# Separating semaphore waits from the two-head matmuls on the tensor engine and from the clears of M_t on the pool engine

A Trainium2 kernel in raw Bass, reviewed for correctness before it was run.

## The reference

~~~python
import jax, jax.numpy as jnp
from jax import lax
import numpy as np
D_MODEL = 2048
BATCH = 1
SEQ = 512
DEPTH = 1
D_MIX = D_MODEL
HEAD_DIM = 64
RWKV_WIDTH = D_MIX // 2
FOX_WIDTH = D_MIX - RWKV_WIDTH
RWKV_HEADS = RWKV_WIDTH // HEAD_DIM
FOX_HEADS = FOX_WIDTH // HEAD_DIM
DECAY_LORA = max(32, int(round(1.8 * D_MODEL ** 0.5 / 32)) * 32)
ICLR_LORA = max(32, int(round(1.8 * D_MODEL ** 0.5 / 32)) * 32)
GATE_LORA = max(32, int(round(0.6 * D_MODEL ** 0.8 / 32)) * 32)
RWKV_COLS = 3 * RWKV_WIDTH + DECAY_LORA + ICLR_LORA + GATE_LORA
FOX_COLS = 3 * FOX_WIDTH + FOX_HEADS
N_IN = RWKV_COLS + FOX_COLS
D_FF = -(-(8 * D_MODEL) // (3 * 256)) * 256
PLE_DIM = 256
BLOCK_Q = 128
RMS_EPS = 1e-6
GN_EPS = 64e-5
kernel_name = "rwkv7_fox_hybrid_layer"
def rmsnorm(x, g, eps=RMS_EPS):
    xf = x.astype(jnp.float32)
    y = xf * lax.rsqrt(jnp.mean(xf * xf, axis=-1, keepdims=True) + eps)
    return (y * g.astype(jnp.float32)).astype(x.dtype)
def token_shift(u):
    return jnp.pad(u, ((0, 0), (1, 0), (0, 0)))[:, :-1]
def rwkv7_scan(r, w, k, v, kk, a):
    b, s, h, n = r.shape
    seq_first = lambda t: jnp.swapaxes(t, 0, 1)
    def step(state, inp):
        r_t, w_t, k_t, v_t, kk_t, a_t = inp
        sa = jnp.einsum('bhvk,bhk->bhv', state, -kk_t)
        state = (state * w_t[:, :, None, :]
                 + sa[..., None] * (kk_t * a_t)[:, :, None, :]
                 + v_t[..., None] * k_t[:, :, None, :])
        y_t = jnp.einsum('bhvk,bhk->bhv', state, r_t)
        return state, y_t
    state0 = jnp.zeros((b, h, n, n), jnp.float32)
    _, y = lax.scan(step, state0, tuple(seq_first(t) for t in (r, w, k, v, kk, a)))
    return seq_first(y)
def rwkv7_mix(u, mu, w0, w2, a0, a2, g2, k_k, k_a, r_k, lnx_g, lnx_b):
    b, s, _ = u.shape
    u = (u + (token_shift(u) - u) * mu).astype(jnp.float32)
    r, k, v, xw, xa, xg = jnp.split(
        u, np.cumsum([RWKV_WIDTH, RWKV_WIDTH, RWKV_WIDTH, DECAY_LORA, ICLR_LORA]).tolist(), axis=-1)
    w_log = -jax.nn.softplus(-(w0 + jnp.tanh(xw) @ w2)) - 0.5
    decay = jnp.exp(-jnp.exp(w_log))
    a = jax.nn.sigmoid(a0 + xa @ a2)
    g = jax.nn.sigmoid(xg) @ g2
    heads = lambda t: t.reshape(b, s, RWKV_HEADS, HEAD_DIM)
    kk = heads(k * k_k)
    kk = kk / jnp.maximum(jnp.linalg.norm(kk, axis=-1, keepdims=True), 1e-12)
    k = k * (1.0 + (a - 1.0) * k_a)
    rh, kh, vh = heads(r), heads(k), heads(v)
    y = rwkv7_scan(rh, heads(decay), kh, vh, kk, heads(a))
    mean = jnp.mean(y, axis=-1, keepdims=True)
    var = jnp.mean(jnp.square(y - mean), axis=-1, keepdims=True)
    y = ((y - mean) * lax.rsqrt(var + GN_EPS)).reshape(b, s, RWKV_WIDTH) * lnx_g + lnx_b
    bonus = jnp.sum(rh * kh * r_k, axis=-1, keepdims=True) * vh
    y = (y + bonus.reshape(b, s, RWKV_WIDTH)) * g
    return y
def fox_mix(u, q_norm_g, k_norm_g, fgate_b):
    b, s, _ = u.shape
    q, k, v, f_raw = jnp.split(u, [FOX_WIDTH, 2 * FOX_WIDTH, 3 * FOX_WIDTH], axis=-1)
    heads = lambda t: t.reshape(b, s, FOX_HEADS, HEAD_DIM).astype(jnp.float32)
    q = rmsnorm(heads(q), q_norm_g)
    k = rmsnorm(heads(k), k_norm_g)
    v = heads(v)
    log_f = jax.nn.log_sigmoid(f_raw.astype(jnp.float32) + fgate_b)
    c = jnp.cumsum(log_f, axis=1).transpose(0, 2, 1)
    scale = HEAD_DIM ** -0.5
    outs = []
    for blk in range(s // BLOCK_Q):
        s0, s1 = blk * BLOCK_Q, (blk + 1) * BLOCK_Q
        scores = jnp.einsum('bqhd,bkhd->bhqk', q[:, s0:s1], k[:, :s1]) * scale
        bias = c[:, :, s0:s1, None] - c[:, :, None, :s1]
        causal = jnp.arange(s1)[None, :] <= (s0 + jnp.arange(BLOCK_Q))[:, None]
        scores = jnp.where(causal, scores + bias, -jnp.inf)
        probs = jax.nn.softmax(scores, axis=-1)
        outs.append(jnp.einsum('bhqk,bkhd->bqhd', probs, v[:, :s1]))
    return jnp.concatenate(outs, axis=1).reshape(b, s, FOX_WIDTH)
def setup_inputs(seed: int = 0) -> dict:
    key = jax.random.key(seed)
    ks = jax.random.split(key, 32)
    nrm = lambda k, shape, sc: jax.random.normal(k, shape, jnp.float32) * sc
    uni = lambda k, shape, lo, hi: jax.random.uniform(k, shape, jnp.float32, lo, hi)
    L = DEPTH
    return {
        "x": nrm(ks[0], (BATCH, SEQ, D_MODEL), 1.0),
        "p": nrm(ks[1], (DEPTH, BATCH, SEQ, PLE_DIM), 1.0),
        "attn_norm_g": 1.0 + nrm(ks[2], (L, D_MODEL), 0.02),
        "w_in": nrm(ks[3], (L, D_MODEL, N_IN), D_MODEL ** -0.5),
        "shift_mu": uni(ks[4], (L, RWKV_COLS), 0.0, 1.0),
        "w0": uni(ks[5], (L, RWKV_WIDTH), -6.0, 1.0),
        "w2": nrm(ks[6], (L, DECAY_LORA, RWKV_WIDTH), 0.5 * DECAY_LORA ** -0.5),
        "a0": nrm(ks[7], (L, RWKV_WIDTH), 0.1),
        "a2": nrm(ks[8], (L, ICLR_LORA, RWKV_WIDTH), 0.5 * ICLR_LORA ** -0.5),
        "g2": nrm(ks[9], (L, GATE_LORA, RWKV_WIDTH), GATE_LORA ** -0.5),
        "k_k": 0.85 + nrm(ks[10], (L, RWKV_WIDTH), 0.05),
        "k_a": 1.0 + nrm(ks[11], (L, RWKV_WIDTH), 0.05),
        "r_k": nrm(ks[12], (L, RWKV_HEADS, HEAD_DIM), 0.1),
        "lnx_g": 1.0 + nrm(ks[13], (L, RWKV_WIDTH), 0.02),
        "lnx_b": nrm(ks[14], (L, RWKV_WIDTH), 0.02),
        "q_norm_g": 1.0 + nrm(ks[15], (L, HEAD_DIM), 0.02),
        "k_norm_g": 1.0 + nrm(ks[16], (L, HEAD_DIM), 0.02),
        "fgate_b": uni(ks[17], (L, FOX_HEADS), 1.0, 6.0),
        "w_out": nrm(ks[18], (L, D_MIX, D_MODEL), D_MIX ** -0.5),
        "ffn_norm_g": 1.0 + nrm(ks[19], (L, D_MODEL), 0.02),
        "w_gate": nrm(ks[20], (L, D_MODEL, D_FF), D_MODEL ** -0.5),
        "w_up": nrm(ks[21], (L, D_MODEL, D_FF), D_MODEL ** -0.5),
        "w_down": nrm(ks[22], (L, D_FF, D_MODEL), D_FF ** -0.5),
        "ple_proj": nrm(ks[23], (L, PLE_DIM, D_MODEL), PLE_DIM ** -0.5),
        "ple_norm_g": 1.0 + nrm(ks[24], (L, D_MODEL), 0.02),
        "ple_gate_norm_g": 1.0 + nrm(ks[25], (L, D_MODEL), 0.02),
        "ple_gate_w": nrm(ks[26], (L, D_MODEL, D_MODEL), D_MODEL ** -0.5),
        "ple_gate_b": nrm(ks[27], (L, D_MODEL), 0.02),
    }
def reference(x, p, attn_norm_g, w_in, shift_mu, w0, w2, a0, a2, g2, k_k, k_a, r_k,
              lnx_g, lnx_b, q_norm_g, k_norm_g, fgate_b, w_out, ffn_norm_g, w_gate,
              w_up, w_down, ple_proj, ple_norm_g, ple_gate_norm_g, ple_gate_w, ple_gate_b):
    h = x
    for i in range(DEPTH):
        u = rmsnorm(h, attn_norm_g[i]) @ w_in[i]
        u_rwkv, u_fox = u[..., :RWKV_COLS], u[..., RWKV_COLS:]
        y_rwkv = rwkv7_mix(u_rwkv, shift_mu[i], w0[i], w2[i], a0[i], a2[i], g2[i],
                           k_k[i], k_a[i], r_k[i], lnx_g[i], lnx_b[i])
        y_fox = fox_mix(u_fox, q_norm_g[i], k_norm_g[i], fgate_b[i])
        y = jnp.concatenate([y_rwkv, y_fox], axis=-1).astype(h.dtype)
        h = h + y @ w_out[i]
        hn = rmsnorm(h, ffn_norm_g[i])
        h = h + (jax.nn.silu(hn @ w_gate[i]) * (hn @ w_up[i])) @ w_down[i]
        e = rmsnorm(p[i] @ ple_proj[i], ple_norm_g[i])
        gate = jax.nn.sigmoid(rmsnorm(h, ple_gate_norm_g[i]) @ ple_gate_w[i] + ple_gate_b[i])
        h = h + gate * e
    return h
_drawn_inputs = setup_inputs
def setup_inputs(seed=0):
    import zlib
    import numpy as np
    out = dict(_drawn_inputs(seed))
    spreads = {}
    factors = {'attn_norm_g': 3.745,
     'w2': 6.316,
     'a0': 3.718,
     'k_k': 24.826,
     'k_a': 2.961,
     'lnx_g': 46.332,
     'lnx_b': 49.682,
     'q_norm_g': 8.0,
     'k_norm_g': 8.0,
     'ffn_norm_g': 4.532,
     'ple_norm_g': 56.64,
     'ple_gate_norm_g': 64.0,
     'ple_gate_b': 64.0}
    for name, (base, spread) in spreads.items():
        noise = np.random.default_rng([zlib.crc32(name.encode()), seed]).standard_normal(out[name].shape)
        drawn = base * np.exp(spread * noise) if base else spread * noise
        out[name] = __import__('jax').numpy.asarray(drawn.astype(out[name].dtype))
    for name, factor in factors.items():
        out[name] = (out[name] * factor).astype(out[name].dtype)
    return out
~~~

## The kernel before

This version passed the check below.

Parts that the change does not touch are left out, as marked.

~~~python
import math
import concourse.bass as bass
from concourse import mybir
F32 = mybir.dt.float32
F32R = mybir.dt.float32r
BF16 = mybir.dt.bfloat16
U32 = mybir.dt.uint32
ALU = mybir.AluOpType
ACT = mybir.ActivationFunctionType
AX = mybir.AxisListType
P = 128
SEQ = 512
D_MODEL = 2048
KT = D_MODEL // P
HALF = KT // 2
TT = SEQ // P
HD = 64
GROUPS = 4
GH = 4
LORA = 96
LORA_SLABS = 4
GROUP_SLABS = 12
IN_SLABS = LORA_SLABS + GROUPS * GROUP_SLABS
OUT_SLABS = D_MODEL // P
D_FF = 5632
CHUNKS = 4
CF = D_FF // P // CHUNKS
DOWN_HALVES = (6, CF - 6)
N_OUT = IN_SLABS
N_FFN = N_OUT + OUT_SLABS
CHUNK_SLABS = 2 * CF + OUT_SLABS
N_PROJ = N_FFN + CHUNKS * CHUNK_SLABS
PROJ_SLABS = 2
PROJ_TILES = 8
N_GATE = N_PROJ + PROJ_SLABS
TILE_GATE = N_PROJ + PROJ_SLABS * PROJ_TILES
LEVELS = 6
CH = 64
NC = SEQ // CH
ROUND_AT, SUBTRACT_AT = ((0, 8), (0, 3)), ((0, 8), (2, 4))
ITEMS_START, ITEM_STEPS = 5, 5
PARTS = {"scores": 0, "exp": 1, "scale": 2, "turn": 7, "values": 9}
GRAM_SLOTS = (1, 3, 5, 7)
INIT_V_SLOT, INIT_T_SLOT, LEVEL0_SLOT = 4, 6, 10
X_SLOTS = tuple(9 + 4 * m for m in range(LEVELS))
D_SLOTS = tuple(11 + 4 * m for m in range(LEVELS))
CHAIN_SLOT, CHAIN_STEP = 34, 7
U_AT, STATE_AT = 2, 4
NORM_X, NORM_FFN, NORM_GATE, NORM_E = 1, 2, 3, 4
DECAY = math.exp(-0.5)
RMS_EPS, GN_EPS = 1e-6, 64e-5
C_ID, C_ONE, C_BLK, C_I64, C_MASK, C_LEVEL = 0, P, 2 * P, 3 * P, 3 * P + CH, 4 * P + CH
C_COL = C_LEVEL + 2 * LEVELS * CH
PAR = {}
# ... lines 55 to 57 left out
N_PAR = sum(w for _, w in PAR.values())
MU_K, MU_R, MU_V, K_K, K_A, R_K, W0, A0, LN_G, LN_B = range(10)
NG_PAR = 10
# ... lines 61 to 63 left out
def layer(nc, d):
    sems = {}
    def S(name):
        if name not in sems:
            sems[name] = nc.alloc_semaphore(name)
        return sems[name]
    scratch = {}
    def own_wait(eng, place=1):
        t = scratch[eng.engine]
        if eng.engine == mybir.EngineType.DVE:
# ... lines 74 to 78 left out
    f32 = lambda name, shape: nc.dram_tensor(name, shape, F32)
# ... lines 80 to 141 left out
    AR = sb("AR", [P, 2, 2, SEQ])
# ... lines 143 to 174 left out
    carried = sb("carried", [P, 2, HD])
    bk_tok = sb("bk_tok", [P, 2, 2, HD])
    R0_t = sb("R0_t", [P, 2, HD])
    U_t = sb("U_t", [P, 2, HD])
    psum = [nc.alloc_psum_tensor(f"bank{i}", [P, SEQ], F32) for i in range(8)]
    aux, b3, b4, b5, b6, b7 = psum[2:]
    def gain_of(name):
        a, w = PAR[name]
        return par[:, a:a + w]
    def const(c, n=P):
        return consts[:, c:c + n]
    def repeated(c, width, count):
        return consts[:, c:c + width].unsqueeze(1).to_broadcast([P, count, width])
    ident = consts[:, C_I64:C_I64 + CH]
    CB_RMS, CB_GN, CB_KK = range(3)
    cb = lambda i: ccol[:, i:i + 1]
    raw_landed = [S("raw_landed_first_half"), S("raw_landed_second_half")]
    hi_ready, lo_ready, weights_used = S("hi_ready"), S("lo_ready"), S("weights_used")
    tile_evacuated = S("tile_evacuated")
    ring_slots = lambda n_par, half: 2 * n_par + half
    def load_slab(sp, n, src, cols=(HALF * P, HALF * P), start=0):
        for half in range(2):
            after(sp, lo_ready, 2 * n + half - 1)
            sp.dma_start(raw[:, half, 0:cols[half]], src[:, sum(cols[:half]):sum(cols[:half + 1])]
                         ).then_inc(raw_landed[half], 16)
    def round_slab(act, n, par2, cols=(HALF * P, HALF * P), halves=(0, 1)):
        for half in halves:
            act.wait_ge(raw_landed[half], 16 * (n + 1))
            after(act, weights_used, 2 * n + half - 3)
            nc.scalar.activation(w_hi[:, ring_slots(par2, half), 0:cols[half]], raw[:, half, 0:cols[half]],
                                 ACT.Copy).then_inc(hi_ready, 1)
    def subtract_slab(dve, n, par2, cols=(HALF * P, HALF * P), halves=(0, 1)):
        for half in halves:
            dve.wait_ge(hi_ready, 2 * n + half + 1)
            s = ring_slots(par2, half)
            nc.vector.tensor_tensor(w_lo[:, s, 0:cols[half]], raw[:, half, 0:cols[half]],
                                    w_hi[:, s, 0:cols[half]].bitcast(F32), ALU.subtract).then_inc(lo_ready, 1)
    def three_products(out, s, col, x_hi, x_lo, start, stop):
        w_h, w_l = w_hi[:, s, col:col + P], w_lo[:, s, col:col + P]
        nc.tensor.matmul(out, w_h, x_hi, start=start, stop=False, skip_group_check=True)
        nc.tensor.matmul(out, w_h, x_lo, start=False, stop=False, skip_group_check=True)
        return nc.tensor.matmul(out, w_l, x_hi, start=False, stop=stop, skip_group_check=True)
    def multiply_slab(pe, n, par2, x_hi, x_lo, kts=(HALF, HALF), side=None, input_ready=None):
        after(pe, tile_evacuated, n - 1)
        kt = 0
        for half in range(2):
            pe.wait_ge(lo_ready, 2 * n + half + 1)
            for k in range(kts[half]):
                if side is not None:
                    side(kt)
                if input_ready is not None:
                    input_ready(kt)
                last = three_products(psum[par2][:], ring_slots(par2, half), k * P, x_hi[:, kt, :], x_lo[:, kt, :],
                                      kt == 0, kt == sum(kts) - 1)
                kt += 1
            last.then_inc(weights_used, 1)
    bank_b = [b3, b4, b5, b6, b7]
    s_bank = [b3, b4]
    pt_bank = [b5, b6]
    hp = lambda j: slice(HD * (j % 2), HD * (j % 2) + HD)
    tok = lambda tt: slice(tt * P, (tt + 1) * P)
    chunk = lambda c: slice(c * CH, (c + 1) * CH)
    def both_heads(out, weights, moving, start, stop, done=None):
        for h in range(2):
            ins = nc.tensor.matmul(out[hp(h)], weights[hp(h)], moving[hp(h)], start=start, stop=stop,
                                   skip_group_check=True)
            if done is not None:
                ins.then_inc(done, 1)
    def pe_rwkv_prep(pe, s, kt, g):
        ft, kind = s // 3, s % 3
        f = 2 * g + ft
        if kind == 0 and kt == 8:
            if ft == 0:
                pe.wait_ge(S("g_weights_landed"), 32 * (g + 1))
                pe.wait_ge(S("tanh_ready"), 1)
                pe.wait_ge(S("xa_ready"), 1)
                if not (isinstance(g, int) and g == 0):
                    pe.wait_ge(S("fox_v_tok_ready"), 2 * g)
                else:
                    pe.wait_ge(S("norm_ready"), NORM_X)
            else:
                pe.wait_ge(S("v_st_ready"), f)
            nc.tensor.matmul(aux[:], w2a2[0:LORA, 0, tok(ft)], tanh_w[0:LORA, :], start=True, stop=True
                             ).then_inc(S("z_done"), 1)
        if kind == 0 and kt == 10:
            pe.wait_ge(S("sigmoid_z_ready"), f + 1)
            nc.tensor.matmul(aux[:], w2a2[0:LORA, 1, tok(ft)], xa_t[0:LORA, :], start=True, stop=True
                             ).then_inc(S("a_done"), 1)
        if kind == 1 and kt == 5:
            pe.wait_ge(S("k_square_ready"), f + 1)
            pe.wait_ge(S("a_ready"), f + 1)
            nc.tensor.matmul(aux[:], const(C_BLK), t1[:], start=True, stop=True).then_inc(S("k_sum_done"), 1)
        if kind == 2 and kt == 4:
            pe.wait_ge(S("rk_ready"), f + 1)
            pe.wait_ge(S("k_sum_ready"), f + 1)
            nc.tensor.matmul(aux[:], const(C_BLK), t1[:], start=True, stop=True).then_inc(S("bonus_done"), 1)
        if s == 3 and kt == 4:
            pe_values(pe, 2 * g)
    def pe_values(pe, f):
        pe.wait_ge(S("v_mixed"), f + 1)
        pe.wait_ge(S("bonus_ready"), f + 1)
        for c in range(NC):
            both_heads(aux[:, chunk(c)], t2[:, chunk(c)], ident, True, True, S("v_turned") if c == NC - 1 else None)
    def pe_fox_values(pe, g, ft):
        pe.wait_ge(tile_evacuated, LORA_SLABS + GROUP_SLABS * g + GROUP_SLABS - 1 + ft)
        for tt in range(TT):
            last = nc.tensor.transpose(aux[:, tok(tt)], u_t[:, 1 + tt * P:1 + (tt + 1) * P], const(C_ID))
        last.then_inc(S("fox_v_turned"), 1)
    def pe_fox_prep(pe, s, kt, g):
        if kt != 4 or s < 6:
            return
        if s == 6:
            pe_values(pe, 2 * g + 1)
            return
        c = s - 7
        if c < 4:
            pe.wait_ge(S("fox_square_ready"), 4 * g + c + 1)
            if c == 0:
                pe.wait_ge(S("v_st_ready"), 2 * g + 2)
            else:
                pe.wait_ge(S("fox_rstd_ready"), 4 * g + c)
            nc.tensor.matmul(aux[:], const(C_BLK), t1[:], start=True, stop=True).then_inc(S("fox_sum_done"), 1)
        else:
            pe.wait_ge(S("fox_rstd_ready"), 4 * g + 4)
            pe_fox_values(pe, g, 0)
    mean_bank, var_bank, gate_bank = (b5, b6), (b7, b5), (b6, b7)
    def pe_finish(pe, s, kt, gp):
        if s != 0:
            return
        if kt in (1, 2):
            ft = kt - 1
            pe.wait_ge(S("Y_ready"), NC * gp + NC)
            nc.tensor.matmul(mean_bank[ft][:], const(C_BLK), AR[:, ft, 1, :], start=True, stop=True
                             ).then_inc(S("y_sum_done"), 1)
        if kt == 2:
            pe.wait_ge(S("fox_v_tok_ready"), 2 * gp + 1)
            pe_fox_values(pe, gp, 1)
        if kt in (4, 5):
            ft = kt - 4
            pe.wait_ge(S("y_squared"), 2 * gp + ft + 1)
            nc.tensor.matmul(var_bank[ft][:], const(C_BLK), (t1, t2)[ft][:], start=True, stop=True
                             ).then_inc(S("y_var_done"), 1)
        if kt in (7, 9):
            ft = (kt - 7) // 2
            if ft == 0:
                pe.wait_ge(S("g2_landed"), 16 * (gp + 1))
                pe.wait_ge(S("sig_g_ready"), 2)
                pe.wait_ge(S("y_centered"), 2 * gp + 2)
            else:
                pe.wait_ge(S("y_std_ready"), 2 * gp + 1)
            for k in range(2):
                last = nc.tensor.matmul(gate_bank[ft][:], g2_t[:, k, tok(ft)], sig_g[:, k, :], start=k == 0,
                                        stop=k == 1)
            last.then_inc(S("g_done"), 1)
    def attention_item(s, kt, part):
        st = KT * s + kt - ITEMS_START - PARTS[part]
        return st // ITEM_STEPS if st % ITEM_STEPS == 0 and 0 <= st < 4 * TT * ITEM_STEPS else None
    def pe_attention(pe, s, kt, gp):
        q = attention_item(s, kt, "scores")
        if q is not None:
            j, i = q // TT, q % TT
            if q == 0:
                pe.wait_ge(S("fox_qk_ready"), 4 * gp + 4)
                pe.wait_ge(S("c_rows_landed"), 32 * (gp + 1))
            if q >= 2:
                pe.wait_ge(S("probs_ready"), 16 * gp + q - 1)
            n = (i + 1) * P
            bank = s_bank[q % 2]
            nc.tensor.matmul(bank[:, 0:n], q_aug[0:HD + 2, j, tok(i)], k_aug[0:HD + 2, j, 0:n],
                             start=True, stop=False, skip_group_check=True)
            nc.tensor.matmul(bank[:, tok(i)], id16[:, 0:P], id16[:, P:2 * P],
                             start=False, stop=True, skip_group_check=True).then_inc(S("scores_done"), 1)
        q = attention_item(s, kt, "turn")
        if q is not None:
            i = q % TT
            pe.wait_ge(S("probs_normed"), 16 * gp + q + 1)
            if q == 0:
                pe.wait_ge(S("y_std_ready"), 2 * gp + 2)
            if q == 1:
                pe.wait_ge(S("y_rwkv_ready"), 2 * gp + 1)
            if q >= 2:
                pe.wait_ge(S("probs_T_ready"), 16 * gp + q - 1)
            for kb in range(i + 1):
                last = nc.tensor.transpose(pt_bank[q % 2][:, tok(kb)], probs[:, q % 2, tok(kb)], const(C_ID))
            last.then_inc(S("probs_turned"), 1)
        q = attention_item(s, kt, "values")
        if q is not None and q % TT == TT - 1:
            j = q // TT
            pe.wait_ge(S("probs_T_ready"), 16 * gp + q + 1)
            if j == 0:
                pe.wait_ge(S("fox_v_tok_ready"), 2 * gp + 2)
                pe.wait_ge(S("y_rwkv_ready"), 2 * gp + 2)
            if j == 2:
                pe.wait_ge(S("o_ready"), 2 * gp + 1)
            for kb in range(TT):
                last = nc.tensor.matmul(b7[hp(j), kb * P:SEQ], fv_tok[:, kb, j * HD:(j + 1) * HD],
                                        probs_T[:, kb, kb * P:SEQ], start=kb == 0, stop=kb == TT - 1,
                                        skip_group_check=True)
            last.then_inc(S("pv_done"), 1)
    slot_of = lambda s, kt: KT * (s - 6) + kt
    gram_bank, level_bank, v_bank, y_bank = (b3, b4, b5, b6), (b3, b4), (b5, b6), (b4, b5)
    halves_of = [range(half * NC, (half + 1) * NC) for half in range(2)]
    keys_of = lambda i: M_t[:, i // 2, i % 2, 0, 0:CH]
    column = lambda i: slice(i % NC * CH, (i % NC + 1) * CH)
    def chain_step(st):
        c, k = (st - CHAIN_SLOT) // CHAIN_STEP, (st - CHAIN_SLOT) % CHAIN_STEP
        return (c, k) if 0 <= c < NC else (None, None)
    def pe_grams(pe, st, g):
        if st not in GRAM_SLOTS:
            return
        p = GRAM_SLOTS.index(st)
        if p == 0:
            pe.wait_ge(S("K_ready"), 2 * g + 2)
            pe.wait_ge(S("R_ready"), 2 * g + 2)
        if p < 2 and not (isinstance(g, int) and g == 0):
            pe.wait_ge(S("probs_ready"), 16 * g)
            pe.wait_ge(S("probs_T_ready"), 16 * g)
        for c in (2 * p, 2 * p + 1):
            if c >= 4:
                pe.wait_ge(S("M_ready"), NC * g + c - 3)
            for i, (ft, lhs) in enumerate(((0, B_t), (0, K_t), (1, B_t), (1, K_t))):
                both_heads(gram_bank[c % 4][:, tok(i)], lhs[:, ft, chunk(c)], AR[:, ft, :, chunk(c)], True, True,
                           S("grams_done") if i == 3 else None)
    def pe_levels(pe, st, g):
        if st == LEVEL0_SLOT:
            pe.wait_ge(S("M_ready"), NC * g + NC)
            for half in range(2):
                for i in halves_of[half]:
                    both_heads(level_bank[half][:, column(i)], keys_of(i), ident, True, True,
                               S("keys_turned") if i % NC == NC - 1 else None)
        if st in X_SLOTS[1:]:
            m = X_SLOTS.index(st)
            for half in range(2):
                pe.wait_ge(S("T_ready"), 10 * g + 2 * (m - 1) + half + 1)
                for i in halves_of[half]:
                    both_heads(level_bank[half][:, column(i)], keys_of(i), T_t[:, i, :], True, True,
                               S("X_done") if i % NC == NC - 1 else None)
        if st in D_SLOTS[1:]:
            m = D_SLOTS.index(st)
            pe.wait_ge(S("V_ready"), 12 * g + 2 * m)
            if m < LEVELS - 1:
                for half in range(2):
                    pe.wait_ge(S("X_ready"), 10 * g + 2 * (m - 1) + half + 1)
                    for i in halves_of[half]:
                        both_heads(level_bank[half][:, column(i)], V_t[:, i, :], X_t[:, i, :], True, True,
                                   S("dT_done") if i % NC == NC - 1 else None)
            for half in range(2):
                pe.wait_ge(S("X_ready"), 10 * g + 2 * (m - 1) + half + 1)
                for i in halves_of[half]:
                    both_heads(v_bank[half][:, column(i)], X_t[:, i, :], V_t[:, i, :], True, True,
                               S("dV_done") if i % NC == NC - 1 else None)
    def pe_chain(pe, st, g):
        c, k = chain_step(st)
        if c is None:
            return
        b = NC * g + c
        entering = state[:, c % 2]
        if k == 0:
            if c == 0:
                pe.wait_ge(S("V_ready"), 12 * g + 12)
                pe.wait_ge(S("v_st_ready"), 2 * g + 2)
                if not (isinstance(g, int) and g == 0):
                    pe.wait_ge(S("o_ready"), 2 * g)
            else:
                pe.wait_ge(S("state_ready"), (NC - 1) * g + c)
            for ft in range(2):
                if c > 0:
                    both_heads(b3[:, chunk(ft)], AR[:, ft, 0, chunk(c)], entering[:, ft, :], ft == 0, False)
                both_heads(b3[:, chunk(ft)], M_t[:, c, ft, 1, 0:CH], v_st[:, c, ft, :], c == ft == 0, True,
                           S("R0_done") if ft == 1 else None)
            for i, (lhs, ft) in enumerate(((B_t, 0), (B_t, 1), (K_t, 0), (K_t, 1))):
                if c < NC - 1:
                    both_heads(b7[:, chunk(i)], lhs[:, ft, chunk(c)], ident, True, True,
                               S("bk_turned") if i == 3 else None)
            if c >= 2:
                pe.wait_ge(S("Y_ready"), b - 1)
            for ft in range(2):
                if c > 0:
                    both_heads(y_bank[c % 2][:, chunk(ft)], entering[:, ft, :], AR[:, ft, 1, chunk(c)], ft == 0,
                               False)
                both_heads(y_bank[c % 2][:, chunk(ft)], v_st[:, c, ft, :], M_t[:, c, ft, 1, CH:2 * CH],
                           c == ft == 0, False)
        if k == U_AT:
            pe.wait_ge(S("R0_ready"), b + 1)
            for ft in range(2):
                both_heads(b3[:, chunk(2 + ft)], V_t[:, 2 * c + ft, :], R0_t[:, ft, :], ft == 0, True,
                           S("U_done") if ft == 1 else None)
        if k == STATE_AT:
            pe.wait_ge(S("U_ready"), b + 1)
            if c < NC - 1:
                pe.wait_ge(S("bk_tok_ready"), (NC - 1) * g + c + 1)
                for ft in range(2):
                    both_heads(b6[:, chunk(ft)], bk_tok[:, 0, ft, :], U_t[:, ft, :], ft == 0, False)
                    both_heads(b6[:, chunk(ft)], bk_tok[:, 1, ft, :], v_st[:, c, ft, :], False, True,
                               S("state_step_done") if ft == 1 else None)
            for ft in range(2):
                both_heads(y_bank[c % 2][:, chunk(ft)], U_t[:, ft, :], M_t[:, c, ft, 0, CH:2 * CH], False, True,
                           S("Y_done") if ft == 1 else None)
    def pe_recurrence(pe, s, kt, g):
        pe_grams(pe, slot_of(s, kt), g)
        pe_levels(pe, slot_of(s, kt), g)
        pe_chain(pe, slot_of(s, kt), g)
    def act_rwkv_prep(act, s, kt, g):
        ft, kind = s // 3, s % 3
        f = 2 * g + ft
        gp_col = lambda c: g_par[:, ft, c:c + 1]
        if kind == 0 and kt == 8:
            act.wait_ge(S("z_done"), f + 1)
            act.wait_ge(S("g_par_landed"), 16 * (g + 1))
            nc.scalar.activation(sg_t[:], aux[:], ACT.Sigmoid, bias=gp_col(W0)).then_inc(S("sigmoid_z_ready"), 1)
        if kind == 0 and kt == 10:
            act.wait_ge(S("a_done"), f + 1)
            nc.scalar.activation(a_t[:], aux[:], ACT.Sigmoid, bias=gp_col(A0)).then_inc(S("a_ready"), 1)
        if kind == 0 and kt == 12:
            act.wait_ge(S("d_ready"), f + 1)
            act.wait_ge(S("st_exponent_ready"), f + 1)
            act.wait_ge(S("d_prev_ready"), f + 1)
            nc.scalar.activation(pi_t[:], d_t[:], ACT.Exp, scale=DECAY).then_inc(S("inverse_decay_ready"), 1)
            act.wait_ge(S("inverse_decay_ready"), f + 1)
            nc.scalar.activation(d_t[:], d_t[:], ACT.Exp, scale=-DECAY)
            nc.scalar.activation(sg_t[:], sg_t[:], ACT.Exp, scale=-DECAY)
            nc.scalar.activation(st_scale[:, ft, 0:NC - 1], small[:, 0:NC - 1], ACT.Exp,
                                 scale=-DECAY).then_inc(S("decays_ready"), 1)
        if kind == 1 and kt == 1:
            act.wait_ge(S("k_mixed"), f + 1)
            nc.scalar.activation(t1[:], t2[:], ACT.Square, scale=gp_col(K_K)).then_inc(S("k_square_ready"), 1)
        if kind == 1 and kt == 6:
            act.wait_ge(S("k_sum_ready"), f + 1)
            nc.scalar.activation(t1[:], t1[:], ACT.Ln, scale=2.0 ** 16).then_inc(S("k_log_ready"), 1)
            act.wait_ge(S("k_log_ready"), f + 1)
            nc.scalar.activation(t1[:], t1[:], ACT.Exp, scale=-0.5, bias=cb(CB_KK)).then_inc(S("k_rnorm_ready"), 1)
        if kind == 2 and kt == 5:
            act.wait_ge(S("bonus_done"), f + 1)
            if not (isinstance(g, int) and g == 0):
                act.wait_ge(S("y_plus_bonus"), 2 * g)
            nc.scalar.activation(bonus[:, ft, :], aux[:], ACT.Copy).then_inc(S("bonus_ready"), 1)
        if s == 3 and kt == 5:
            act_values(act, g, 0)
    def act_values(act, g, ft):
        act.wait_ge(S("v_turned"), 2 * (2 * g + ft + 1))
        nc.scalar.activation(v_st[:, :, ft, :], aux[:].rearrange("p (t c) -> p t c", t=NC), ACT.Copy
                             ).then_inc(S("v_st_ready"), 1)
    def act_fox_values(act, gf, ft):
        act.wait_ge(S("fox_v_turned"), gf + 1)
        nc.scalar.activation(fv_tok[:, :, tok(ft)], aux[:].rearrange("p (t c) -> p t c", t=TT), ACT.Copy
                             ).then_inc(S("fox_v_tok_ready"), 1)
    def act_fox_prep(act, s, kt, g):
        if s == 6 and kt == 5:
            act_values(act, g, 1)
        c = s - 7
        if 0 <= c < 4 and kt == 2:
            act.wait_ge(tile_evacuated, LORA_SLABS + GROUP_SLABS * g + s)
            nc.scalar.activation(t1[:], u_t[:, 1:SEQ + 1], ACT.Square).then_inc(S("fox_square_ready"), 1)
        if 0 <= c < 4 and kt == 5:
# ... lines 529 to 755 left out
    LN_SLOT = 9
    def level_mask(m, lower):
        return repeated(C_LEVEL + (2 * m + lower) * CH, CH, NC).bitcast(U32)
    def dve_recurrence(dve, s, kt, g):
# ... lines 760 to 762 left out
        for c in range(NC):
            if st == GRAM_SLOTS[c // 2] + c % 2:
                dve.wait_ge(S("grams_done"), 2 * (NC * g + c + 1))
                dve.wait_ge(S("M_cleared"), NC * g + c + 1)
                own_wait(dve, 1 + c % 4)
                nc.vector.copy_predicated(M_t[:, c].rearrange("p f n c -> p (f n) c"),
                                          repeated(C_MASK, 2 * CH, 4).bitcast(U32),
                                          gram_bank[c % 4][:].rearrange("p (n c) -> p n c", n=4)
                                          ).then_inc(S("M_ready"), 1)
        half_of = lambda t, half: t[:, half * NC:(half + 1) * NC, :]
        if st == LEVEL0_SLOT:
            keys = M_t[:].rearrange("p c f n k -> p (c f) n k")[:, :, 0, 0:CH]
            dve.wait_ge(S("M_ready"), NC * g + NC)
            dve.wait_ge(S("identity_set"), 2 * g + 2)
            for half in range(2):
                own_wait(dve, 1 + half)
                nc.vector.copy_predicated(half_of(V_t, half), level_mask(0, 0), half_of(keys, half)
                                          ).then_inc(S("V_ready"), 1)
            for half in range(2):
                dve.wait_ge(S("keys_turned"), 2 * (2 * g + half + 1))
                own_wait(dve, 3 + half)
                nc.vector.copy_predicated(half_of(T_t, half), level_mask(0, 1), by_chunk(level_bank[half][:])
                                          ).then_inc(S("T_ready"), 1)
        if st in D_SLOTS[1:]:
            m = D_SLOTS.index(st)
            for half in range(2):
                if m < LEVELS - 1:
                    dve.wait_ge(S("dT_done"), 2 * (8 * g + 2 * (m - 1) + half + 1))
                    own_wait(dve, 1 + half)
                    nc.vector.copy_predicated(half_of(T_t, half), level_mask(m, 1), by_chunk(level_bank[half][:])
                                              ).then_inc(S("T_ready"), 1)
            for half in range(2):
                dve.wait_ge(S("dV_done"), 2 * (10 * g + 2 * (m - 1) + half + 1))
                own_wait(dve, 3 + half)
                nc.vector.copy_predicated(half_of(V_t, half), level_mask(m, 0), by_chunk(v_bank[half][:])
                                          ).then_inc(S("V_ready"), 1)
        c, k = chain_step(st)
        if k == STATE_AT and c < NC - 1:
            dve.wait_ge(S("state_step_done"), 2 * ((NC - 1) * g + c + 1))
            if c > 0:
                dve.wait_ge(S("carried_ready"), (NC - 2) * g + c)
            for ft in range(2):
                scale = st_scale[:, ft, c:c + 1]
                if c == 0:
                    ins = nc.vector.tensor_scalar(state[:, 1, ft, :], b6[:, chunk(ft)], scale, None, ALU.mult)
                else:
                    ins = nc.vector.scalar_tensor_tensor(out=state[:, (c + 1) % 2, ft, :], in0=b6[:, chunk(ft)],
                                                         scalar=scale, in1=carried[:, ft, :], op0=ALU.mult,
                                                         op1=ALU.add)
            ins.then_inc(S("state_ready"), 1)
    def pool_rwkv_prep(pool, s, kt, g):
        if s % 3 == 0 and kt == 11:
            pool.wait_ge(S("d_ready"), 2 * g + s // 3 + 1)
            nc.gpsimd.tensor_tensor(sg_t[:], d_t[:], sg_t[:], ALU.subtract).then_inc(S("d_prev_ready"), 1)
    def pool_attention(pool, s, kt, gp):
        q = attention_item(s, kt, "scale")
        if q is not None:
            n = (q % TT + 1) * P
            pool.wait_ge(S("rsum_ready"), 16 * gp + q + 1)
            own_wait(pool, 1 + q % 2)
            nc.gpsimd.tensor_scalar(probs[:, q % 2, 0:n], probs[:, q % 2, 0:n], small[:, 12 + q % 2:13 + q % 2],
                                    1.0, ALU.mult, ALU.mult).then_inc(S("probs_normed"), 1)
    def pool_clear(pool, c, g):
        if c == 0:
            pool.wait_ge(S("K_ready"), 2 * g + 2)
            pool.wait_ge(S("R_ready"), 2 * g + 2)
        if c == NC // 2:
            pool.wait_ge(S("c_stored"), 32)
            if not (isinstance(g, int) and g == 0):
                pool.wait_ge(S("pv_done"), 4 * g)
        nc.gpsimd.memset(M_t[:, c], 0.0).then_inc(S("M_cleared"), 1)
    def pool_recurrence(pool, s, kt, g):
        st = slot_of(s, kt)
        if st < NC // 2:
            pool_clear(pool, NC // 2 + st, g)
        c, k = chain_step(st)
        if k == 0 and 0 < c < NC - 1:
            pool.wait_ge(S("state_ready"), (NC - 1) * g + c)
            own_wait(pool, 3)
            for ft in range(2):
                ins = nc.gpsimd.tensor_scalar(carried[:, ft, :], state[:, c % 2, ft, :], st_scale[:, ft, c:c + 1],
                                              1.0, ALU.mult, ALU.mult)
            ins.then_inc(S("carried_ready"), 1)
    def dve_arrival_lora(dve, m):
        if m == 0:
            dve.wait_ge(S("norm_ready"), NORM_X)
        if m == 2:
            dve.wait_ge(S("xa_ready"), 1)
        if m == 3:
            dve.wait_ge(S("lora_mixed"), 2)
        evacuate(dve, m, m % 2).then_inc(tile_evacuated, 1)
        dve.wait_ge(S("shift_ready"), m + 1)
        if m == 2:
            dve.wait_ge(S("tanh_ready"), 1)
        if m == 3:
            dve.wait_ge(S("sig_g_ready"), 1)
        dst = xa_t if m == 1 else t2
        nc.vector.scalar_tensor_tensor(out=dst[:], in0=t1[:], scalar=gain_of("mu")[:, m:m + 1],
                                       in1=u_t[:, 1:SEQ + 1], op0=ALU.mult, op1=ALU.add
                                       ).then_inc(S("xa_ready") if m == 1 else S("lora_mixed"), 1)
        if m == 0:
            fs = slice(LORA, LORA + 16)
            dve.wait_ge(S("lora_mixed"), 1)
            nc.vector.tensor_scalar(cf[fs, 0, :], t2[fs, :], gain_of("f_bias")[fs, :], None, ALU.add
                                    ).then_inc(S("forget_step"), 1)
            dve.wait_ge(S("forget_step"), 1)
            nc.vector.scalar_tensor_tensor(out=cf[fs, 1, :], in0=cf[fs, 0, :], scalar=-1.0, in1=cf[fs, 0, :],
                                           op0=ALU.mult, op1=ALU.max).then_inc(S("forget_step"), 1)
            dve.wait_ge(S("forget_log_step"), 2)
            nc.vector.scalar_tensor_tensor(out=cf[fs, 1, :], in0=cf[fs, 0, :], scalar=0.0, in1=cf[fs, 1, :],
                                           op0=ALU.min, op1=ALU.subtract).then_inc(S("forget_step"), 1)
            dve.wait_ge(S("forget_step"), 3)
            for tt in range(TT):
                if tt:
                    dve.wait_ge(S("forget_step"), 3 + tt)
                nc.vector.tensor_tensor_scan(cf[fs, 0, tok(tt)], ones[fs, :], cf[fs, 1, tok(tt)],
                                             cf[fs, 0, tt * P - 1:tt * P] if tt else 0.0, ALU.mult, ALU.add
                                             ).then_inc(S("forget_step"), 1)
            dve.wait_ge(S("forget_step"), 3 + TT)
            nc.vector.tensor_scalar(cf[fs, 1, :], cf[fs, 0, :], -1.0, None, ALU.mult).then_inc(S("c_ready"), 1)
    def act_arrival_lora(act, m):
        if m == 0:
            act.wait_ge(S("lora_mixed"), 1)
            nc.scalar.activation(tanh_w[0:LORA, :], t2[0:LORA, :], ACT.Tanh).then_inc(S("tanh_ready"), 1)
            fs = slice(LORA, LORA + 16)
            act.wait_ge(S("forget_step"), 2)
            nc.scalar.activation(cf[fs, 1, :], cf[fs, 1, :], ACT.Exp, scale=-1.0).then_inc(S("forget_log_step"), 1)
            act.wait_ge(S("forget_log_step"), 1)
            nc.scalar.activation(cf[fs, 1, :], cf[fs, 1, :], ACT.Ln, bias=1.0).then_inc(S("forget_log_step"), 1)
        if m >= 2:
            act.wait_ge(S("lora_mixed"), m)
            nc.scalar.activation(sig_g[:, m - 2, :], t2[:], ACT.Sigmoid).then_inc(S("sig_g_ready"), 1)
    def pool_arrival_lora(pool, m):
        pool.wait_ge(tile_evacuated, m + 1)
        nc.gpsimd.tensor_tensor(t1[:], u_t[:, 0:SEQ], u_t[:, 1:SEQ + 1], ALU.subtract).then_inc(S("shift_ready"), 1)
    def hn_steps(gain):
        def on_act(act, o, tile, idx, norm):
# ... lines 900 to 902 left out
            act.wait_ge(S("h_summed"), idx + norm)
            own_wait(act)
            nc.scalar.activation(sq_s[:], h_t[:, o, :], ACT.Square).then_inc(S("h_squared"), 1)
        def on_dve(dve, o, idx):
# ... lines 907 to 927 left out
    TAIL_TILES = [*range(6), *range(8, 14), 6, 7, 14, 15]
# ... lines 929 to 942 left out
    with nc.Block() as block:
        @block.sync
        def _(sp):
# ... lines 946 to 954 left out
            sp.dma_start(ccol[:], d["consts"][:, C_COL:C_COL + 8]).then_inc(S("ones_landed"), 16)
            sp.dma_start(consts[:], d["consts"]).then_inc(S("consts_landed"), 16)
            sp.dma_start(id16[:], d["id16"]).then_inc(S("consts_landed"), 16)
            def load_params(g):
                sp.dma_start(g_par[:], d["g_params"][g]).then_inc(S("g_par_landed"), 16)
# ... lines 960 to 1035 left out
        def _(pe):
            for n in range(LORA_SLABS):
                multiply_slab(pe, n, n % 2, in_hi, in_lo,
                              input_ready=(lambda kt: pe.wait_ge(S("in_ready"), kt + 1)) if n == 0 else None)
                if n == 1:
                    pe.wait_ge(S("consts_landed"), 32)
                    pe.wait_ge(S("ones_landed"), 32)
                    pe.wait_ge(S("x_summed_dve"), KT // 2)
# ... lines 1044 to 1263 left out
        def _(dve):
# ... lines 1265 to 1283 left out
            dve.wait_ge(S("ones_landed"), 32)
            dve.wait_ge(S("consts_landed"), 32)
            dve.wait_ge(S("q_gain_ready"), 1)
            dve.wait_ge(S("aug_ones_ready"), 2)
# ... lines 1288 to 1422 left out
        def _(pool):
# ... lines 1424 to 1439 left out
            pool.wait_ge(S("aug_ones_ready"), 2)
            pool.wait_ge(S("consts_landed"), 32)
            for n in range(1, LORA_SLABS):
                pool_arrival_lora(pool, n - 1)
# ... lines 1444 to 1486 left out
def kernel(x, p, attn_norm_g, w_in, shift_mu, w0, w2, a0, a2, g2, k_k, k_a, r_k, lnx_g, lnx_b, q_norm_g,
# ... lines 1488 to 1492 left out
    A = lambda v: np.asarray(v)[0]
    wi, mu = A(w_in), A(shift_mu)
    RW = 1024
# ... lines 1496 to 1552 left out
    d = {k: nc.dram_tensor(k, v.shape, mybir.dt.from_np(v.dtype), kind="ExternalInput").ap()
         for k, v in arrays.items()}
    d["out"] = nc.dram_tensor("out", [KT, P, SEQ], F32, kind="ExternalOutput").ap()
# ... lines 1556 to 1559 left out
~~~

## The change

The change keeps the waits that guard real work from riding on the instruction they guard. On the tensor engine a helper, `wait_apart`, adds a wait on `consts_landed` that is already met, placed between the real wait and the first matmul of each two-head batch. On the pool engine the clears of `M_t` that follow waits, at `c` 0 and `NC // 2`, get the `own_wait` scratch instruction that other pool and vector work already uses. Arithmetic, buffers and producer/consumer counts are meant to stay as they were.

~~~diff
--- before.py
+++ after.py
@@ -233,8 +233,10 @@
     pt_bank = [b5, b6]
     hp = lambda j: slice(HD * (j % 2), HD * (j % 2) + HD)
     tok = lambda tt: slice(tt * P, (tt + 1) * P)
     chunk = lambda c: slice(c * CH, (c + 1) * CH)
+    def wait_apart(pe):
+        pe.wait_ge(S("consts_landed"), 32)
     def both_heads(out, weights, moving, start, stop, done=None):
         for h in range(2):
             ins = nc.tensor.matmul(out[hp(h)], weights[hp(h)], moving[hp(h)], start=start, stop=stop,
                                    skip_group_check=True)
@@ -272,8 +274,9 @@
             pe_values(pe, 2 * g)
     def pe_values(pe, f):
         pe.wait_ge(S("v_mixed"), f + 1)
         pe.wait_ge(S("bonus_ready"), f + 1)
+        wait_apart(pe)
         for c in range(NC):
             both_heads(aux[:, chunk(c)], t2[:, chunk(c)], ident, True, True, S("v_turned") if c == NC - 1 else None)
     def pe_fox_values(pe, g, ft):
         pe.wait_ge(tile_evacuated, LORA_SLABS + GROUP_SLABS * g + GROUP_SLABS - 1 + ft)
@@ -391,22 +394,25 @@
             pe.wait_ge(S("probs_T_ready"), 16 * g)
         for c in (2 * p, 2 * p + 1):
             if c >= 4:
                 pe.wait_ge(S("M_ready"), NC * g + c - 3)
+            wait_apart(pe)
             for i, (ft, lhs) in enumerate(((0, B_t), (0, K_t), (1, B_t), (1, K_t))):
                 both_heads(gram_bank[c % 4][:, tok(i)], lhs[:, ft, chunk(c)], AR[:, ft, :, chunk(c)], True, True,
                            S("grams_done") if i == 3 else None)
     def pe_levels(pe, st, g):
         if st == LEVEL0_SLOT:
             pe.wait_ge(S("M_ready"), NC * g + NC)
+            wait_apart(pe)
             for half in range(2):
                 for i in halves_of[half]:
                     both_heads(level_bank[half][:, column(i)], keys_of(i), ident, True, True,
                                S("keys_turned") if i % NC == NC - 1 else None)
         if st in X_SLOTS[1:]:
             m = X_SLOTS.index(st)
             for half in range(2):
                 pe.wait_ge(S("T_ready"), 10 * g + 2 * (m - 1) + half + 1)
+                wait_apart(pe)
                 for i in halves_of[half]:
                     both_heads(level_bank[half][:, column(i)], keys_of(i), T_t[:, i, :], True, True,
                                S("X_done") if i % NC == NC - 1 else None)
         if st in D_SLOTS[1:]:
@@ -414,13 +420,15 @@
             pe.wait_ge(S("V_ready"), 12 * g + 2 * m)
             if m < LEVELS - 1:
                 for half in range(2):
                     pe.wait_ge(S("X_ready"), 10 * g + 2 * (m - 1) + half + 1)
+                    wait_apart(pe)
                     for i in halves_of[half]:
                         both_heads(level_bank[half][:, column(i)], V_t[:, i, :], X_t[:, i, :], True, True,
                                    S("dT_done") if i % NC == NC - 1 else None)
             for half in range(2):
                 pe.wait_ge(S("X_ready"), 10 * g + 2 * (m - 1) + half + 1)
+                wait_apart(pe)
                 for i in halves_of[half]:
                     both_heads(v_bank[half][:, column(i)], X_t[:, i, :], V_t[:, i, :], True, True,
                                S("dV_done") if i % NC == NC - 1 else None)
     def pe_chain(pe, st, g):
@@ -436,8 +444,9 @@
                 if not (isinstance(g, int) and g == 0):
                     pe.wait_ge(S("o_ready"), 2 * g)
             else:
                 pe.wait_ge(S("state_ready"), (NC - 1) * g + c)
+            wait_apart(pe)
             for ft in range(2):
                 if c > 0:
                     both_heads(b3[:, chunk(ft)], AR[:, ft, 0, chunk(c)], entering[:, ft, :], ft == 0, False)
                 both_heads(b3[:, chunk(ft)], M_t[:, c, ft, 1, 0:CH], v_st[:, c, ft, :], c == ft == 0, True,
@@ -447,23 +456,27 @@
                     both_heads(b7[:, chunk(i)], lhs[:, ft, chunk(c)], ident, True, True,
                                S("bk_turned") if i == 3 else None)
             if c >= 2:
                 pe.wait_ge(S("Y_ready"), b - 1)
+                wait_apart(pe)
             for ft in range(2):
                 if c > 0:
                     both_heads(y_bank[c % 2][:, chunk(ft)], entering[:, ft, :], AR[:, ft, 1, chunk(c)], ft == 0,
                                False)
                 both_heads(y_bank[c % 2][:, chunk(ft)], v_st[:, c, ft, :], M_t[:, c, ft, 1, CH:2 * CH],
                            c == ft == 0, False)
         if k == U_AT:
             pe.wait_ge(S("R0_ready"), b + 1)
+            wait_apart(pe)
             for ft in range(2):
                 both_heads(b3[:, chunk(2 + ft)], V_t[:, 2 * c + ft, :], R0_t[:, ft, :], ft == 0, True,
                            S("U_done") if ft == 1 else None)
         if k == STATE_AT:
             pe.wait_ge(S("U_ready"), b + 1)
             if c < NC - 1:
                 pe.wait_ge(S("bk_tok_ready"), (NC - 1) * g + c + 1)
+            wait_apart(pe)
+            if c < NC - 1:
                 for ft in range(2):
                     both_heads(b6[:, chunk(ft)], bk_tok[:, 0, ft, :], U_t[:, ft, :], ft == 0, False)
                     both_heads(b6[:, chunk(ft)], bk_tok[:, 1, ft, :], v_st[:, c, ft, :], False, True,
                                S("state_step_done") if ft == 1 else None)
@@ -829,8 +842,10 @@
         if c == NC // 2:
             pool.wait_ge(S("c_stored"), 32)
             if not (isinstance(g, int) and g == 0):
                 pool.wait_ge(S("pv_done"), 4 * g)
+        if c in (0, NC // 2):
+            own_wait(pool, 4)
         nc.gpsimd.memset(M_t[:, c], 0.0).then_inc(S("M_cleared"), 1)
     def pool_recurrence(pool, s, kt, g):
         st = slot_of(s, kt)
         if st < NC // 2:
~~~

## The check

The check is the build for the chip, then a run in the instruction-level simulator with its race detector on. The run must end, and the outputs must be finite and agree with the reference within bounds. The ways it can end:

A. it passes
B. a data race: two accesses to the same memory (SBUF, PSUM or DRAM) that nothing orders, a PSUM bank conflict among them
C. a semaphore race: a wait that different increments can meet, or an increment or clear that is not ordered with a wait and can change what the wait sees
D. deadlock or hang: instructions wait on each other for ever, whether the build finds the cycle, the simulator stops, or the run times out
E. NaN or inf turns up in an output or on the way
F. wrong values: finite, but they differ from the reference by more than the check allows
G. a read of memory that was never written or still holds another tile's data, or an access out of bounds
H. the build refuses the kernel: no space, an operand or instruction that the hardware rules do not allow, or a check of the builder such as low-precision accumulation
I. the chip stops the program with an error

## The review, before the run

**`wait_apart` count.** `consts_landed` gets 16 from the load of `consts` and 16 from the load of `id16`, 32 in all. No clear or third increment is visible. The PE already waits for 32 at slab `n == 1`, before any group work, so the new wait is always met. It cannot block, and 32 needs both loads. The value is constant, so trips with a register `g` are safe.

**`wait_apart` placement.** Each call follows the existing waits and removes none. In `pe_chain` at `STATE_AT`, `if c < NC - 1` is split in two. The `bk_tok_ready` wait still precedes the `b6` products, and the `U_ready` wait still precedes the `y_bank` products. Start/stop flags, banks and the `both_heads` increments are unchanged. Safe.

**M_t itself.** The memset order and the one `M_cleared` increment per chunk are untouched. DVE still waits for `NC * g + c + 1`. `own_wait` comes after the pool's real waits, so the clear is not moved ahead of them. Safe.

**The scratch place on the pool engine.** This is the only new memory access. The body of `own_wait` is partly hidden, but `t = scratch[eng.engine]` and the `place` argument point to a tiny write into a per-engine scratch tile. Existing callers choose places so that a place is rewritten only after a semaphore round trip:

- DVE uses `1 + c % 4` for the grams. The PE waits for `M_ready` of chunk `c-4` before the grams of `c`, so `grams_done` orders the rewrite.
- Pool uses `1 + q % 2` in attention, where neighbouring `q` need not be ordered by `rsum_ready`.
- Pool place 3 in the chain is ordered by `carried_ready`, then DVE, then the next `state_ready`.

The kernel also waits on an engine's own semaphores for same-engine hazards. `dve.wait_ge(S("xa_ready"), 1)` precedes the evacuation at `m == 2`, apparently so that DVE does not overwrite `u_t` under its own read. ACT waits for its own `inverse_decay_ready` before overwriting `d_t`. Program order on DVE or ACT is therefore evidently not accepted as ordering, and likely not on the pool either.

The new line uses place 4 twice per group, at `c == 0` and `c == 4`. An edge from the first write to the second would need a pool increment at or after the first and a pool wait that depends on it, directly or through another engine, or an explicit drain.

- After `c == 0` the visible pool increments are `M_cleared` 1 to 4 of the group. DVE first waits for one at slot `GRAM_SLOTS[0]` = 1.
- The pool writes place 4 again at slot 0, before any result of that DVE work could come back.
- Its waits there are `c_stored >= 32`, which comes from the forget-gate store, and `pv_done >= 4 * g`, which comes from the previous group's attention. For `g == 0` the second is not even issued.
- For later groups the last attention scale falls at s = 5, kt = 2. That is probably before the `c == 0` clear, which needs this group's `R_ready`, so `pv_done` does not cover it.
- The call site for `c` 0 to 3 is left out. An arrival wait on `tile_evacuated` may lie between, but nothing visible makes that evacuation depend on the clear.

So two pool writes to one scratch location appear to be unordered, first in group 0. The value would not matter, but a race detector would report it. Distinct places for the two halves would avoid it.

From `c == 4` of one group to `c == 0` of the next, `M_cleared`, `M_ready` and the later `K_ready` give a path. Safe.

**Scratch width.** DVE already uses place 4, the pool only 1 to 3 in visible code. If the pool tile were narrower, the build would refuse or the access would leave the tile. A shared shape is likelier.

**Numerics, NaN.** No arithmetic changes, and scratch contents feed nothing visible.

**Least trust:** `own_wait(pool, 4)` under `if c in (0, NC // 2)`. The doubt is the hidden body of `own_wait` and the hidden call of the first four clears.

A 0.39, B 0.51, C 0.02, D 0.02, E 0.005, F 0.01, G 0.015, H 0.02, I 0.01
Forecast: B.

## The result

The version failed with a data race.

~~~text
RaceCondition: Single-core race (core 0)
WRITE(scratch_pool_56) without proper synchronization with prior op WRITE(scratch_pool_56) which is Pool instruction #25, but this WRITE is only synchronized with Pool instructions through #24.
Prior Instruction I-9988 :  PL TensorTensor wait:S[R_ready]>=2 out=[dt.float32@scratch_pool_56_set+4:[[8, 128], [1, 1]]] in=[dt.float32@scratch_pool_56_set:[[8, 128], [1, 1]], dt.float32@scratch_pool_56_set:[[8, 128], [1, 1]]] op=AluOpType.add 
Current Instruction I-9994 :  PL TensorTensor wait:S[c_stored]>=32 out=[dt.float32@scratch_pool_56_set+4:[[8, 128], [1, 1]]] in=[dt.float32@scratch_pool_56_set:[[8, 128], [1, 1]], dt.float32@scratch_pool_56_set:[[8, 128], [1, 1]]] op=AluOpType.add 
~~~

## The repair

A later version passed the same check. Against the failing version:

~~~diff
--- before.py
+++ after.py
@@ -228,20 +228,20 @@
                                       kt == 0, kt == sum(kts) - 1)
                 kt += 1
             last.then_inc(weights_used, 1)
     bank_b = [b3, b4, b5, b6, b7]
     s_bank = [b3, b4]
     pt_bank = [b5, b6]
     hp = lambda j: slice(HD * (j % 2), HD * (j % 2) + HD)
     tok = lambda tt: slice(tt * P, (tt + 1) * P)
     chunk = lambda c: slice(c * CH, (c + 1) * CH)
-    def wait_apart(pe):
-        pe.wait_ge(S("consts_landed"), 32)
+    def own_matmul(bank):
+        nc.tensor.matmul(bank[0:32, 0:1], id16[:, 0:32], id16[:, 0:1], start=True, stop=True, skip_group_check=True)
     def both_heads(out, weights, moving, start, stop, done=None):
         for h in range(2):
             ins = nc.tensor.matmul(out[hp(h)], weights[hp(h)], moving[hp(h)], start=start, stop=stop,
                                    skip_group_check=True)
             if done is not None:
                 ins.then_inc(done, 1)
     def pe_rwkv_prep(pe, s, kt, g):
         ft, kind = s // 3, s % 3
         f = 2 * g + ft
@@ -269,19 +269,19 @@
         if kind == 2 and kt == 4:
             pe.wait_ge(S("rk_ready"), f + 1)
             pe.wait_ge(S("k_sum_ready"), f + 1)
             nc.tensor.matmul(aux[:], const(C_BLK), t1[:], start=True, stop=True).then_inc(S("bonus_done"), 1)
         if s == 3 and kt == 4:
             pe_values(pe, 2 * g)
     def pe_values(pe, f):
         pe.wait_ge(S("v_mixed"), f + 1)
         pe.wait_ge(S("bonus_ready"), f + 1)
-        wait_apart(pe)
+        own_matmul(aux)
         for c in range(NC):
             both_heads(aux[:, chunk(c)], t2[:, chunk(c)], ident, True, True, S("v_turned") if c == NC - 1 else None)
     def pe_fox_values(pe, g, ft):
         pe.wait_ge(tile_evacuated, LORA_SLABS + GROUP_SLABS * g + GROUP_SLABS - 1 + ft)
         for tt in range(TT):
             last = nc.tensor.transpose(aux[:, tok(tt)], u_t[:, 1 + tt * P:1 + (tt + 1) * P], const(C_ID))
         last.then_inc(S("fox_v_turned"), 1)
     def pe_fox_prep(pe, s, kt, g):
         if kt != 4 or s < 6:
@@ -389,98 +389,98 @@
         if p == 0:
             pe.wait_ge(S("K_ready"), 2 * g + 2)
             pe.wait_ge(S("R_ready"), 2 * g + 2)
         if p < 2 and not (isinstance(g, int) and g == 0):
             pe.wait_ge(S("probs_ready"), 16 * g)
             pe.wait_ge(S("probs_T_ready"), 16 * g)
         for c in (2 * p, 2 * p + 1):
             if c >= 4:
                 pe.wait_ge(S("M_ready"), NC * g + c - 3)
-            wait_apart(pe)
+            own_matmul(gram_bank[c % 4])
             for i, (ft, lhs) in enumerate(((0, B_t), (0, K_t), (1, B_t), (1, K_t))):
                 both_heads(gram_bank[c % 4][:, tok(i)], lhs[:, ft, chunk(c)], AR[:, ft, :, chunk(c)], True, True,
                            S("grams_done") if i == 3 else None)
     def pe_levels(pe, st, g):
         if st == LEVEL0_SLOT:
             pe.wait_ge(S("M_ready"), NC * g + NC)
-            wait_apart(pe)
+            own_matmul(level_bank[0])
             for half in range(2):
                 for i in halves_of[half]:
                     both_heads(level_bank[half][:, column(i)], keys_of(i), ident, True, True,
                                S("keys_turned") if i % NC == NC - 1 else None)
         if st in X_SLOTS[1:]:
             m = X_SLOTS.index(st)
             for half in range(2):
                 pe.wait_ge(S("T_ready"), 10 * g + 2 * (m - 1) + half + 1)
-                wait_apart(pe)
+                own_matmul(level_bank[half])
                 for i in halves_of[half]:
                     both_heads(level_bank[half][:, column(i)], keys_of(i), T_t[:, i, :], True, True,
                                S("X_done") if i % NC == NC - 1 else None)
         if st in D_SLOTS[1:]:
             m = D_SLOTS.index(st)
             pe.wait_ge(S("V_ready"), 12 * g + 2 * m)
             if m < LEVELS - 1:
                 for half in range(2):
                     pe.wait_ge(S("X_ready"), 10 * g + 2 * (m - 1) + half + 1)
-                    wait_apart(pe)
+                    own_matmul(level_bank[half])
                     for i in halves_of[half]:
                         both_heads(level_bank[half][:, column(i)], V_t[:, i, :], X_t[:, i, :], True, True,
                                    S("dT_done") if i % NC == NC - 1 else None)
             for half in range(2):
-                pe.wait_ge(S("X_ready"), 10 * g + 2 * (m - 1) + half + 1)
-                wait_apart(pe)
+                if m == LEVELS - 1:
+                    pe.wait_ge(S("X_ready"), 10 * g + 2 * (m - 1) + half + 1)
+                    own_matmul(v_bank[half])
                 for i in halves_of[half]:
                     both_heads(v_bank[half][:, column(i)], X_t[:, i, :], V_t[:, i, :], True, True,
                                S("dV_done") if i % NC == NC - 1 else None)
     def pe_chain(pe, st, g):
         c, k = chain_step(st)
         if c is None:
             return
         b = NC * g + c
         entering = state[:, c % 2]
         if k == 0:
             if c == 0:
                 pe.wait_ge(S("V_ready"), 12 * g + 12)
                 pe.wait_ge(S("v_st_ready"), 2 * g + 2)
                 if not (isinstance(g, int) and g == 0):
                     pe.wait_ge(S("o_ready"), 2 * g)
             else:
                 pe.wait_ge(S("state_ready"), (NC - 1) * g + c)
-            wait_apart(pe)
+            if c >= 2:
+                pe.wait_ge(S("Y_ready"), b - 1)
+            own_matmul(b3)
             for ft in range(2):
                 if c > 0:
                     both_heads(b3[:, chunk(ft)], AR[:, ft, 0, chunk(c)], entering[:, ft, :], ft == 0, False)
                 both_heads(b3[:, chunk(ft)], M_t[:, c, ft, 1, 0:CH], v_st[:, c, ft, :], c == ft == 0, True,
                            S("R0_done") if ft == 1 else None)
             for i, (lhs, ft) in enumerate(((B_t, 0), (B_t, 1), (K_t, 0), (K_t, 1))):
                 if c < NC - 1:
                     both_heads(b7[:, chunk(i)], lhs[:, ft, chunk(c)], ident, True, True,
                                S("bk_turned") if i == 3 else None)
-            if c >= 2:
-                pe.wait_ge(S("Y_ready"), b - 1)
-                wait_apart(pe)
             for ft in range(2):
                 if c > 0:
                     both_heads(y_bank[c % 2][:, chunk(ft)], entering[:, ft, :], AR[:, ft, 1, chunk(c)], ft == 0,
                                False)
                 both_heads(y_bank[c % 2][:, chunk(ft)], v_st[:, c, ft, :], M_t[:, c, ft, 1, CH:2 * CH],
                            c == ft == 0, False)
         if k == U_AT:
             pe.wait_ge(S("R0_ready"), b + 1)
-            wait_apart(pe)
+            own_matmul(b3)
             for ft in range(2):
                 both_heads(b3[:, chunk(2 + ft)], V_t[:, 2 * c + ft, :], R0_t[:, ft, :], ft == 0, True,
                            S("U_done") if ft == 1 else None)
         if k == STATE_AT:
             pe.wait_ge(S("U_ready"), b + 1)
             if c < NC - 1:
                 pe.wait_ge(S("bk_tok_ready"), (NC - 1) * g + c + 1)
-            wait_apart(pe)
+            own_matmul(b6)
             if c < NC - 1:
                 for ft in range(2):
                     both_heads(b6[:, chunk(ft)], bk_tok[:, 0, ft, :], U_t[:, ft, :], ft == 0, False)
                     both_heads(b6[:, chunk(ft)], bk_tok[:, 1, ft, :], v_st[:, c, ft, :], False, True,
                                S("state_step_done") if ft == 1 else None)
             for ft in range(2):
                 both_heads(y_bank[c % 2][:, chunk(ft)], U_t[:, ft, :], M_t[:, c, ft, 0, CH:2 * CH], False, True,
                            S("Y_done") if ft == 1 else None)
     def pe_recurrence(pe, s, kt, g):
@@ -838,19 +838,19 @@
     def pool_clear(pool, c, g):
         if c == 0:
             pool.wait_ge(S("K_ready"), 2 * g + 2)
             pool.wait_ge(S("R_ready"), 2 * g + 2)
         if c == NC // 2:
             pool.wait_ge(S("c_stored"), 32)
             if not (isinstance(g, int) and g == 0):
                 pool.wait_ge(S("pv_done"), 4 * g)
         if c in (0, NC // 2):
-            own_wait(pool, 4)
+            own_wait(pool, 4 + c // 4)
         nc.gpsimd.memset(M_t[:, c], 0.0).then_inc(S("M_cleared"), 1)
     def pool_recurrence(pool, s, kt, g):
         st = slot_of(s, kt)
         if st < NC // 2:
             pool_clear(pool, NC // 2 + st, g)
         c, k = chain_step(st)
         if k == 0 and 0 < c < NC - 1:
             pool.wait_ge(S("state_ready"), (NC - 1) * g + c)
             own_wait(pool, 3)
~~~

## Why

**The fault.** `pool_clear` gained these lines:

`if c in (0, NC // 2):`
`    own_wait(pool, 4)`

With `NC = 8` they run at `c == 0` and `c == 4`, and both calls name place 4. The tool shows what `own_wait` issues on the pool engine: a `TensorTensor` add that reads `scratch_pool_56_set` and writes `scratch_pool_56_set+4`, one element in each of 128 partitions. So two pool instructions per group write the same bytes.

**The order of events.** The prior instruction waits for `R_ready>=2`. The code waits for `2 * g + 2`, so this is group 0, `c == 0`. The current instruction carries `c_stored>=32`. In a later group the wait on `pv_done` comes after that one, and at `g == 0` it is skipped, so the pair fits `c == 0` and `c == 4` of group 0.

In pool program order:

1. Waits for `K_ready` and `R_ready`, then the write to place 4 (#25).
2. The clear of chunk 0, which increments `M_cleared`. This is the first visible pool increment after #25.
3. The clears of chunks 1 to 3, whose call is left out.
4. At slot 0, `pool_clear(pool, NC // 2 + st, g)` with `st` 0: wait for `c_stored`, then the second write to place 4.

For step 4 to be ordered after step 1, the pool must either execute an explicit drain between them or wait on a pool increment made at or after #25, directly or through another engine that waits on it and signals the pool afterwards. DVE first waits on `M_cleared` at its slot 1, `GRAM_SLOTS[0]`. The pool's only visible wait in between is `c_stored`. The detector therefore has the second write ordered after pool instructions through #24, one short of #25. Program order on the pool does not count for it.

**The repair.** `own_wait(pool, 4 + c // 4)` gives place 4 at `c == 0` and place 5 at `c == 4`. The access row in the message is 8 elements long, so place 5 fits. The colliding pair no longer shares an address. This removes the conflict rather than hiding it: no order was needed between the two writes, only separate targets. Each place is then written once per group by these calls, and the passing run, which includes the reuse from group to group, reported no race there.

**Lines unrelated to this message.** All the tensor-engine edits: `own_matmul` in place of `wait_apart`, the `Y_ready` wait moved ahead of the first products of a chain step, and the second `X_ready` wait kept only at `m == LEVELS - 1`. None of them touches the pool scratch or adds a wait on the pool.

**Not settled.** The run stopped at the pool race, so it does not show whether the `wait_apart` version of the tensor engine was otherwise sound. No run of the place change alone is shown. Which instruction is #24, and which wait gave the order up to it, is not shown. Whether later groups would have raced too is not shown either; the `pv_done` wait there probably reaches back only to pool work before the `c == 0` clear.

## On a chip

Probably only the checker objects. By the tool's text both instructions add the same source to itself and write the result to the same place, and nothing visible reads it. The Trainium skill's "GPSIMD Engine Reference" says each core serves its own 16 partitions and takes the next instruction after finishing its share, so the two writes to a partition come from one core in turn; the body of `own_wait` is left out, and no chip run is shown.

## The review in hindsight

The review named the cause and the letter. The deciding step was asking, for place 4, which pool increment after the first write could come back to the pool before the second. It found that DVE first waits on `M_cleared` at slot 1 while the pool rewrites at slot 0 behind `c_stored` alone. The message agrees: the first write carries `R_ready>=2`, which is group 0, and the second carries `c_stored>=32`.

A second good step was taking `dve.wait_ge(S("xa_ready"), 1)` and the ACT wait on its own `inverse_decay_ready` as evidence that program order on these engines is not accepted as ordering. Without that, two writes in one queue look harmless.

By its own account the review's doubt lay in the hidden body of `own_wait` and the left-out call of the first four clears; either could have contained a wait that closed the path. That doubt could not be closed from the visible code. The suggested cure, distinct places for the two halves, is what the repair does on the pool engine.

## What to carry to other kernels

A dummy instruction that carries a wait and writes scratch is also a memory access, so its target needs the same ordering check as any buffer. When such a call is added, list every use of the same scratch place and, for each consecutive pair, find the increment, made by a compute instruction of that engine (not by a nop or a DMA) at the first use or after it, that comes back to the engine before the second, or an explicit drain between the two. The race detector here did not accept one engine's program order between two pool writes. Where no such round trip exists and none is needed, give each use its own place within the tile's width, and check the reuse of each place from one loop trip to the next in the same way.
